# A change to a kernel

A Trainium2 kernel in Tile for eight cores. Each change is traced through the code before it is run; then its result is given, and at the end why.

## The inputs

From the reference program:

~~~python
D_MODEL = 1024
BATCH = 1
SEQ = 1024
DEPTH = 1
HEAD_DIM = 64
ATTN_WIDTH = D_MODEL // 2
N_ATTN_HEADS = ATTN_WIDTH // HEAD_DIM
N_KV_HEADS = 2
GQA_GROUP = N_ATTN_HEADS // N_KV_HEADS
KV_WIDTH = N_KV_HEADS * HEAD_DIM
N_BRANCH = 3
MLP_WIDTH = D_MODEL - ATTN_WIDTH
MLP_GROUP_DIM = 64
N_MLP_GROUPS = MLP_WIDTH // MLP_GROUP_DIM
MIX_WIDTH = ATTN_WIDTH + MLP_WIDTH
IN_SIZES = (ATTN_WIDTH, KV_WIDTH, KV_WIDTH, KV_WIDTH, KV_WIDTH, KV_WIDTH, KV_WIDTH,
            N_BRANCH * N_ATTN_HEADS, MLP_WIDTH, MLP_WIDTH)
IN_WIDTH = sum(IN_SIZES)
CMP_LEN = 32
CMP_STRIDE = 16
CMP_HIDDEN = 256
SLC_LEN = 64
SLC_TOPK = 16
WINDOW = 512
QBLK = 64
CHUNK = 128
D_FF = -(-8 * D_MODEL // (3 * 256)) * 256
ALPHA = (2.0 * DEPTH) ** 0.25
BETA = (8.0 * DEPTH) ** -0.25
LN_EPS = 1e-5
NEG = -1e30
FORCED_SCORE = 1e6
kernel_name = "hymba_nsa_gmlp_deepnorm_adaln"
_first_inputs = setup_float32
_narrow_inputs = setup_float32
~~~

The reference program's inputs, by name, type and shape, before any split over the cores:

~~~text
x: bfloat16 [1, 1024, 1024]
c: bfloat16 [1, 1024]
w_ada: bfloat16 [1, 1024, 6144]
b_ada: bfloat16 [1, 6144]
w_in: bfloat16 [1, 1024, 2328]
cmp_pos: bfloat16 [1, 2, 32, 64]
cmp_w1: bfloat16 [1, 2, 2048, 256]
cmp_w2: bfloat16 [1, 2, 256, 64]
vn_g: bfloat16 [1, 512]
vn_b: bfloat16 [1, 512]
w_s: bfloat16 [1, 8, 128, 128]
b_s: bfloat16 [1, 8, 128]
out_g: bfloat16 [1, 1024]
w_o: bfloat16 [1, 1024, 1024]
ln1_g: bfloat16 [1, 1024]
ln1_b: bfloat16 [1, 1024]
w1: bfloat16 [1, 1024, 2816]
w3: bfloat16 [1, 1024, 2816]
w2: bfloat16 [1, 2816, 1024]
ln2_g: bfloat16 [1, 1024]
ln2_b: bfloat16 [1, 1024]
~~~

## The kernel

This version passes the check below.

~~~python
from contextlib import ExitStack
import numpy as np
import ml_dtypes
import concourse.bass as bass
from concourse import libnrt, mybir
G = [list(range(8))]
BF = mybir.dt.bfloat16
F32 = mybir.dt.float32
ACT = mybir.ActivationFunctionType
ALU = mybir.AluOpType
AX = mybir.AxisListType
ALPHA = 2.0 ** 0.25
EPS = 1e-5
NEG = -1e30
P = 128
FF = 2816
NF = 22
NA = 3
def input_shard_spec():
    m = ("core_a", "core_b", "hbm")
    return {
        "x": (None, m, None),
        "c": (None, m),
        "w_ada": (None, m, None),
        "vn_g": (None, m),
        "vn_b": (None, m),
        "w_s": (None, m, None, None),
        "b_s": (None, m, None),
    }
def _aug_tables():
    pos = np.arange(1024)
    q = np.zeros((8, 4, 1024), np.float32)
    for r in range(8):
        q[r, 2:4] = 2.0 ** -(r + 1)
    k = np.zeros((2, 4, 1024), np.float32)
    k[0, 0] = 1
    k[1, 1] = 1
    k[:, 2] = (pos // 8) * 8
    k[:, 3] = pos % 8
    ce = 16 * np.arange(64) + 31
    c = np.zeros((33, 64), np.float32)
    c[2] = (ce // 8) * 8
    c[3] = ce % 8
    c[32] = 1
    return [t.astype(ml_dtypes.bfloat16) for t in (q, k, c)]
def gather_plan(parity, chip):
    phys = [libnrt.logical_to_physical_core_id(8 * chip + r, parity, trn_type="TRN2") for r in range(8)]
    root = libnrt.PhysicalAddress.from_phys(phys[0])
    return [(root, libnrt.get_dma_mask_from_physical(p, phys[0])) for p in phys]
def kernel(tc, ins, outs):
    nc = tc.nc
    out = outs[0]
    V, S, PE, GP, SP = nc.vector, nc.scalar, nc.tensor, nc.gpsimd, nc.sync
    qtab, ktab, ctab = _aug_tables()
    qtab_d = nc.inline_tensor(qtab, name="qtab")
    ktab_d = nc.inline_tensor(ktab, name="ktab")
    ctab_d = nc.inline_tensor(ctab, name="ctab")
    w_in = ins["w_in"][0].rearrange("(k p) f -> p k f", p=P)
    w1v = ins["w1"][0].rearrange("(k p) f -> p k f", p=P)
    w3v = ins["w3"][0].rearrange("(k p) f -> p k f", p=P)
    w2v = ins["w2"][0].rearrange("(k p) f -> p k f", p=P)
    es = ExitStack()
    with es:
        keep = es.enter_context(tc.sbuf_pool(name="keep", bufs=1))
        psum = es.enter_context(tc.psum_pool(name="psum", bufs=1))
        def T(pool, shape, dt, name, **kw):
            return pool.tile(list(shape), dt, name=name, **kw)
        def big(shape=(P, 1024), dt=F32):
            return T(psum, shape, dt, "big", bufs=2)
        def sm(shape, dt=F32):
            return T(psum, shape, dt, "sm", bufs=4)
        def broadcast(pairs, pat, kind):
            with tc.collective(replica_groups=G, shared_outs=[o for o, _, _ in pairs], sems=len(pairs)) as cc:
                todo = []
                for (o, i, pt), sem in zip(pairs, cc.sems):
                    inc = cc.remote_dma_broadcast_einops(o, i, remote_sem=sem, **{kind: pt or pat})
                    todo.append((sem, inc, o))
                for sem, inc, o in todo:
                    cc.wait_inc(sem, inc, acquire=[o])
        w1 = T(keep, [P, 8, FF], BF, "w1")
        w3 = T(keep, [P, 8, FF], BF, "w3")
        wo = T(keep, [P, 8, 1024], BF, "wo")
        xTm = T(keep, [P, 8, P], BF, "xTm")
        ident = T(keep, [P, P], BF, "ident")
        yall = T(keep, [P, 8, P], BF, "yall")
        ln2gr = T(keep, [1, 1024], BF, "ln2gr")
        ln2br = T(keep, [P, 1024], BF, "ln2br")
        hA = T(keep, [P, 8], F32, "hA")
        hB = T(keep, [P, 8], F32, "hB")
        g1a = T(keep, [P, 8], F32, "g1a")
        g2a = T(keep, [P, 8], F32, "g2a")
        colT = T(keep, [P, 72], F32, "colT")
        mhalf = T(keep, [P, 8], F32, "mhalf")
        onesm = T(keep, [P, P], BF, "onesm")
        negm = T(keep, [P, 1], BF, "negm")
        ones1 = T(keep, [P, P], BF, "ones1")
        dumr = T(keep, [P, 1], F32, "dumr")
        epsa = T(keep, [P, 1], F32, "epsa")
        attn_stack = ExitStack()
        attn = attn_stack.enter_context(tc.sbuf_pool(name="attn", bufs=1, side="right"))
        early_stack = ExitStack()
        early = early_stack.enter_context(tc.sbuf_pool(name="early", bufs=1))
        xT = [T(early, [P, 8, 4, P], BF, f"xT{i}") for i in range(2)]
        xs = T(early, [P, 1024], BF, "xs")
        cdup = xs
        wA = T(early, [P, 8, 256], BF, "wA")
        wAs = T(early, [P, 8, 256], BF, "wAs")
        wB = T(early, [P, 8, 259], BF, "wB")
        wad1 = T(early, [P, 2048], BF, "wad1")
        wad2 = T(early, [P, 4096], BF, "wad2")
        ccol = T(early, [P, 1], BF, "ccol")
        cT = T(early, [P, 1], BF, "cT")
        cth = T(early, [P, 1], F32, "cth")
        rows = T(early, [48, P], BF, "rows")
        rows2 = T(early, [24, P], BF, "rows2")
        modA = T(early, [P, 16], F32, "modA")
        modB = T(early, [P, 32], F32, "modB")
        modgA = T(early, [P, 8, 16], F32, "modgA")
        modgB = T(early, [P, 8, 32], F32, "modgB")
        ms1 = T(early, [P, 16], F32, "ms1")
        ms2 = T(early, [P, 32], F32, "ms2")
        sc1 = T(early, [P, 8], F32, "sc1")
        sh1 = T(early, [P, 8], BF, "sh1")
        tsc = T(early, [P, 8], F32, "tsc")
        biasA = T(early, [P, 3], F32, "biasA")
        browB = T(early, [P, 259], BF, "browB")
        cw1 = T(early, [P, 16, P], BF, "cw1")
        cw2 = T(early, [P, 2, 2, 64], BF, "cw2")
        posr = T(early, [16, P], BF, "posr")
        posT = T(early, [P, 16], F32, "posT")
        hid = T(early, [P, 64], BF, "hid")
        hida = T(early, [P, 8, 64], BF, "hida")
        hsel = T(early, [P, 4, 64], BF, "hsel")
        wsn = T(early, [P, P], BF, "wsn")
        tri01 = T(early, [P, P], BF, "tri01")
        wsT = T(attn, [P, P], BF, "wsT")
        qT = T(attn, [P, 1024], BF, "qT")
        ksT = T(attn, [P, 1024], BF, "ksT")
        kwT = T(attn, [P, 1024], BF, "kwT")
        kcT = T(attn, [P, 64], BF, "kcT")
        VV = T(attn, [P, 8, 2, 65], BF, "VV")
        vc1 = T(attn, [64, 65], BF, "vc1")
        maskd = T(attn, [P, P], BF, "maskd")
        maskdT = T(attn, [P, P], BF, "maskdT")
        maskf = T(attn, [P, P], BF, "maskf")
        maskfT = T(attn, [P, P], BF, "maskfT")
        maskc = T(attn, [P, 8, 64], BF, "maskc")
        maskcT = T(attn, [64, 1024], BF, "maskcT")
        uvg = T(attn, [P, 8, 131], BF, "uvg")
        ge = T(attn, [P, 8, P], F32, "ge")
        gate = T(attn, [P, 8, 3], F32, "gate")
        nm = T(attn, [P, 8, 2], BF, "nm")
        mc = T(attn, [P, 8], BF, "mc")
        vn = T(attn, [P, 8, 64], BF, "vn")
        sq = T(attn, [P, 8, 64], F32, "sq")
        Ym = T(attn, [P, 8, 64], F32, "Ym")
        Yc = T(attn, [P, 8, 64], F32, "Yc")
        Yn = T(attn, [P, 8, P], BF, "Yn")
        yT = T(attn, [P, 8, P], BF, "yT")
        ptc = T(attn, [64, 1024], BF, "ptc")
        outg = T(attn, [P, 1], BF, "outg")
        outgf = T(attn, [P, 1], F32, "outgf")
        bsc = T(attn, [P, 1], BF, "bsc")
        vngr = T(attn, [P, 64], BF, "vngr")
        vnbr = T(attn, [P, 64], BF, "vnbr")
        bst = T(attn, [P, 8, 6], F32, "bst")
        bmv = T(attn, [P, 8, 2], F32, "bmv")
        brs = T(attn, [P, 8], F32, "brs")
        ss = T(attn, [P, 16], F32, "ss")
        dum = T(attn, [P, 1], F32, "dum")
        ET = mybir.EngineType
        es.enter_context(tc.manual_schedule(engines={ET.PE, ET.Activation, ET.DVE, ET.SP}))
        S.dma_start(out=ccol[:], in_=ins["c"][0:1].rearrange("o t -> t o"))
        SP.dma_start(out=xs[:], in_=ins["x"][0])
        SP.dma_start(out=wad1[:], in_=ins["w_ada"][0, :, 0:2048])
        SP.dma_start(out=rows[:], in_=ins["b_ada"][0].rearrange("(k p) -> k p", p=P))
        pid = SP.partition_id()
        pidv = V.partition_id()
        off_q = pid * 64
        kvh = pid // 4
        unit_c = (pid // 2) % 2
        half = pid % 2
        def sel(t, fill, pattern, cm, base=0, op=ALU.is_ge):
            GP.affine_select(out=t, in_=t, pattern=pattern, compare_op=op, fill=fill, base=base, channel_multiplier=cm)
        V.memset(ident[:], 1.0)
        sel(ident[:], 0.0, [[-1, P]], 1, op=ALU.is_equal)
        V.memset(dum[:], 0.0)
        S.activation(dum[:], dum[:], ACT.Gelu_apprx_tanh)
        def win(dst, off):
            SP.dma_start(out=dst, in_=w_in[:, :, bass.ds(off, dst.shape[-1])])
        win(wA[:, :, 128:192], 1024 + kvh * 64)
        win(wA[:, :, 192:256], 512 + unit_c * 128 + kvh * 64)
        win(wA[:, :, 0:64], off_q)
        win(wA[:, :, 64:128], 768 + kvh * 64)
        V.memset(mhalf[:], -0.5)
        V.memset(onesm[:], 1.0 / 1024)
        V.memset(negm[:], -1.0 / 1024)
        V.memset(ones1[:], 0.0)
        V.memset(ones1[0:1], 1.0)
        V.memset(browB[:], 0.0)
        V.memset(epsa[:], EPS / ALPHA ** 2)
        eps64 = T(keep, [P, 1], F32, "eps64")
        V.memset(eps64[:], 64 * EPS)
        V.memset(maskd[:], 0.0)
        V.memset(maskdT[:], 0.0)
        V.memset(maskf[:], 0.0)
        V.memset(maskfT[:], 0.0)
        V.memset(tri01[:], 1.0)
        V.memset(maskc[:], 0.0)
        V.memset(maskcT[:], 0.0)
        def flip(src, rows_, cols):
            pt = sm([cols, rows_], BF)
            PE.transpose(pt[:], src, ident[0:rows_, 0:rows_])
            return pt
        S.activation(cth[:], ccol[:], ACT.Tanh, scale=0.5)
        V.tensor_scalar(cth[:], cth[:], 0.5, 0.5, ALU.mult, ALU.add)
        V.tensor_tensor(cT[:], cth[:], ccol[:], ALU.mult)
        ptx = sm([P, 8, P], BF)
        for k in range(8):
            PE.transpose(ptx[:, k, :], xs[:, k * P:(k + 1) * P], ident[:])
        V.tensor_copy(xTm[:, 0:4], ptx[:, 0:4])
        V.tensor_copy(xTm[:, 4:8], ptx[:, 4:8])
        pm = sm([P, 16])
        for t in range(16):
            PE.matmul(pm[:, t:t + 1], lhsT=wad1[:, t * P:(t + 1) * P], rhs=cT[:], start=True, stop=True)
        V.tensor_copy(modA[:], pm[:])
        for t in (qT, ksT, kwT, kcT):
            V.memset(t[64:128], 0.0)
        broadcast([(modgA[:], modA[:], "R p j -> S p R j"), (xT[0][:], xTm[:, 0:4], None), (xT[1][:], xTm[:, 4:8], None)],
                  "R p k t -> S p R k t", "repeat")
        pc = flip(rows[:], 48, P)
        V.tensor_copy(colT[:, 0:48], pc[:])
        def warm(n):
            pw = sm([P, 512])
            for _ in range(n):
                PE.matmul(pw[:], lhsT=ident[:], rhs=xTm[:, 0:4, :], start=True, stop=True)
        warm(14)
        sel(maskd[:], NEG, [[-1, P]], 1)
        sel(maskf[:], NEG, [[1, P]], -1, base=-1)
        sel(maskdT[:], NEG, [[1, P]], -1)
        sel(maskfT[:], NEG, [[-1, P]], 1, base=-1)
        sel(tri01[:], 0.0, [[1, P]], -1)
        sel(maskc[:], NEG, [[128, 8], [-16, 64]], 1, base=-31)
        V.memset(maskc[:, :, 63:64], NEG)
        sel(maskcT[:], NEG, [[1, 1024]], -16, base=-31)
        sel(maskcT[:], NEG, [[0, 1024]], -1, base=62)
        posv = ins["cmp_pos"][0].rearrange("c (h l) d -> c h l d", h=2)
        cw1v = ins["cmp_w1"][0].rearrange("c (h l d) f -> c h d l f", h=2, d=64)
        for hh in range(2):
            SP.dma_start(out=posr[:, 64 * hh:64 * hh + 64], in_=posv[bass.ds(unit_c, 1), hh])
        SP.dma_start(out=qT[64:68, :], in_=qtab_d[bass.ds(pid, 1), :, :])
        for i, n in enumerate(("ln1_g", "ln1_b", "ln2_g")):
            SP.dma_start(out=rows2[8 * i:8 * i + 8], in_=ins[n][0].rearrange("(k p) -> k p", p=P))
        win(wB[:, :, 0:64], 896 + kvh * 64)
        win(wB[:, :, 64:128], 1152 + kvh * 64)
        win(wB[:, :, 128:192], 1304 + off_q)
        win(wB[:, :, 192:256], 1816 + off_q)
        win(wB[:, :, 256:259], 1280 + pid * 3)
        SP.dma_start(out=ksT[64:68, :], in_=ktab_d[0])
        SP.dma_start(out=kwT[64:68, :], in_=ktab_d[1])
        for hh in range(2):
            SP.dma_start(out=cw1[64 * hh:64 * hh + 64], in_=cw1v[bass.ds(unit_c, 1), hh, :, :, bass.ds(half * 128, 128)])
        SP.dma_start(out=cw2[:], in_=ins["cmp_w2"][0].rearrange("c (h p) d -> p c h d", p=P))
        SP.dma_start(out=kcT[64:97, :], in_=ctab_d[:])
        SP.dma_start(out=wsn[:], in_=ins["w_s"][0, 0])
        SP.dma_start(out=bsc[:], in_=ins["b_s"][0].rearrange("o t -> t o"))
        SP.dma_start(out=vngr[:], in_=ins["vn_g"][0:1].broadcast_to([P, 64]))
        SP.dma_start(out=vnbr[:], in_=ins["vn_b"][0:1].broadcast_to([P, 64]))
        for hh in range(2):
            SP.dma_start(out=outg[64 * hh:64 * hh + 64], in_=ins["out_g"][0:1, bass.ds(512 * hh + off_q, 64)].rearrange("o t -> t o"))
        bulk = []
        def bulk_load(o, i, after=None):
            d = SP.dma_start(out=o, in_=i)
            dep = mybir.DependencyInfo(mybir.DependencyClass.Sync, mybir.DependencyReason.DATA)
            if len(bulk) >= 2:
                tc.add_manual_dep(d.ins, bulk[-2].ins.name, dep, reason="pace")
            if after is not None:
                tc.add_manual_dep(d.ins, after.ins.name, dep, reason="gate")
            bulk.append(d)
        bulk_load(wad2[:], ins["w_ada"][0, :, 2048:6144])
        wov = ins["w_o"][0].rearrange("(h s p) f -> h p s f", h=2, p=64)
        for hh in range(2):
            bulk_load(wo[64 * hh:64 * hh + 64], wov[hh])
        bulk_load(ln2gr[:], ins["ln2_g"][:])
        bulk_load(ln2br[:], ins["ln2_b"][0:1].broadcast_to([P, 1024]))
        GATE = 7
        for i in range(GATE):
            o = i * 256
            bulk_load(w1[:, :, o:o + 256], w1v[:, :, o:o + 256])
            bulk_load(w3[:, :, o:o + 256], w3v[:, :, o:o + 256])
        V.memset(VV[:, :, :, 64:65], 1.0)
        V.memset(vc1[:, 64:65], 1.0)
        V.tensor_reduce(ms1[:], modgA[:].rearrange("p r t -> p t r"), AX.X, ALU.add)
        V.scalar_tensor_tensor(sc1[:], ms1[:, 8:16], 1.0, colT[:, 8:16], ALU.add, ALU.add)
        V.tensor_tensor(sh1[:], ms1[:, 0:8], colT[:, 0:8], ALU.add)
        for k in range(8):
            if k % 4 == 3:
                S.activation(wAs[:, k, :], wA[:, k, :], ACT.Copy, scale=sc1[:, k:k + 1])
            else:
                V.tensor_scalar(wAs[:, k, :], wA[:, k, :], sc1[:, k:k + 1], None, ALU.mult)
        pb = sm([P, 3])
        for k in range(8):
            PE.matmul(pb[:, 0:1], lhsT=wA[:, k, 0:128], rhs=sh1[:, k:k + 1], start=(k == 0), stop=(k == 7))
        for k in range(8):
            PE.matmul(pb[:, 1:2], lhsT=wA[:, k, 128:256], rhs=sh1[:, k:k + 1], start=(k == 0), stop=(k == 7))
        for k in range(8):
            PE.matmul(pb[0:64, 2:3], lhsT=wA[:, k, 192:256], rhs=sh1[:, k:k + 1], start=(k == 0), stop=(k == 7))
        V.tensor_copy(biasA[:, 0:2], pb[:, 0:2])
        V.tensor_copy(biasA[0:64, 2:3], pb[0:64, 2:3])
        V.tensor_copy(biasA[64:128, 2:3], pb[64:128, 1:2])
        accs = {(0, 1): sm([P, 512]), (0, 0): sm([P, 512]), (1, 1): big((P, 2, 512))[:, 0, :], (1, 0): big((P, 2, 512))[:, 0, :]}
        def projA(kh, tt, hh):
            for k4 in range(4):
                k = kh * 4 + k4
                PE.matmul(accs[tt, hh][:, :], lhsT=wAs[:, k, tt * 128:tt * 128 + 128], rhs=xT[kh][:, 4 * hh:4 * hh + 4, k4, :],
                          start=(k == 0), stop=(k == 7))
        for tt in (0, 1):
            for hh in (1, 0):
                projA(0, tt, hh)
        for hh in (1, 0):
            projA(1, 0, hh)
        pp = flip(posr[:], 16, P)
        V.tensor_scalar(posT[:], pp[:], biasA[:, 2:3], None, ALU.add)
        pbb = sm([1, 259])
        for k in range(8):
            PE.matmul(pbb[:], lhsT=sh1[:, k:k + 1], rhs=wB[:, k, :], start=(k == 0), stop=(k == 7))
        for hh in (1, 0):
            projA(1, 1, hh)
        for hh in (1, 0):
            pa = accs[0, hh]
            cs = slice(hh * 512, hh * 512 + 512)
            V.tensor_scalar(qT[0:64, cs], pa[0:64], biasA[0:64, 0:1], 0.125, ALU.add, ALU.mult)
            S.activation(ksT[0:64, cs], pa[64:128], ACT.Identity, bias=biasA[64:128, 0:1])
        S.copy(browB[0:1], pbb[:])
        for k in range(8):
            V.tensor_scalar(wB[:, k, :], wB[:, k, :], sc1[:, k:k + 1], None, ALU.mult)
        V.memset(cdup[64:128, 1008:1024], 0.0)
        for hh in (1, 0):
            pa = accs[1, hh]
            cs = slice(hh * 512, hh * 512 + 512)
            S.activation(kwT[0:64, cs], pa[0:64], ACT.Identity, bias=biasA[0:64, 1:2])
            V.tensor_tensor(cdup[0:64, cs].rearrange("p (m l) -> p m l", l=16), pa[64:128].rearrange("p (m l) -> p m l", l=16),
                            posT[0:64].unsqueeze(1).to_broadcast([64, 32, 16]), ALU.add)
            lo = 0 if hh else 16
            n = 512 - lo
            V.tensor_tensor(cdup[64:128, hh * 512 + lo - 16:hh * 512 + 496].rearrange("p (m l) -> p m l", l=16),
                            pa[64:128, lo:512].rearrange("p (m l) -> p m l", l=16),
                            posT[64:128].unsqueeze(1).to_broadcast([64, n // 16, 16]), ALU.add)
        def proj_uv(j):
            pb = sm([P, 2, 131])
            for t in range(2):
                i = 2 * j + t
                PE.matmul(pb[:, t, :], lhsT=ones1[:], rhs=browB[:, 128:259], start=True, stop=False)
                for k in range(8):
                    PE.matmul(pb[:, t, :], lhsT=xT[k // 4][:, i, k % 4, :], rhs=wB[:, k, 128:259], start=False, stop=(k == 7))
            S.copy(uvg[:, 2 * j:2 * j + 2, :], pb[:])
        def proj_val(j, half):
            if half == 0:
                pvs[j] = sm([P, 4, 2, 64])
            pb = pvs[j]
            for t in (2 * half, 2 * half + 1):
                i = 4 * j + t
                PE.matmul(pb[:, t], lhsT=ones1[:], rhs=browB[:, 0:128], start=True, stop=False)
                for k in range(8):
                    PE.matmul(pb[:, t], lhsT=xT[k // 4][:, i, k % 4, :], rhs=wB[:, k, 0:128], start=False, stop=(k == 7))
            if half == 1:
                S.copy(VV[:, 4 * j:4 * j + 4, :, 0:64], pb[:])
        pvs = {}
        def branches(i):
            return ((ksT, 0), (kwT, max(0, i - 4)))
        def maxima(i, b):
            qs = slice(i * P, (i + 1) * P)
            ps = big((P, 2, 512))
            flat = ps[:].rearrange("p a b -> p (a b)")
            for bb in ((0, 1) if i < 4 else (b,)):
                kT, lo = branches(i)[bb]
                n = i + 1 - lo
                dst = ps[:, bb, :] if i < 4 else flat
                def blk(c0, c1, mk):
                    PE.matmul(dst[:, c0 * P:c1 * P], lhsT=qT[0:96, qs], rhs=kT[0:96, (lo + c0) * P:(lo + c1) * P], start=True, stop=mk is None)
                    if mk is not None:
                        PE.matmul(dst[:, c0 * P:c1 * P], lhsT=ident[:], rhs=mk[:], start=False, stop=True)
                c = 0
                if bb == 1 and i >= 4:
                    blk(0, 1, maskf)
                    c = 1
                while c < n - 1:
                    c1 = min(n - 1, (c // 4 + 1) * 4)
                    blk(c, c1, None)
                    c = c1
                blk(n - 1, n, maskd)
            if i >= 4:
                V.tensor_reduce(nm[:, i, b:b + 1], flat[:, 0:n * P], AX.X, ALU.max, negate=True)
            else:
                V.tensor_reduce(nm[:, i, :], ps[:, :, 0:(i + 1) * P], AX.X, ALU.max, negate=True)
        def max_rows(h):
            pmt = sm([P, 512])
            for kk in range(4):
                PE.matmul(pmt[64:66, kk * P:(kk + 1) * P], lhsT=nm[:, 4 * h + kk, :], rhs=ident[:], start=True, stop=True)
            S.copy(qT[64:66, h * 512:h * 512 + 512], pmt[64:66, :])
        V.tensor_scalar(outgf[:], outg[:], 8.0, None, ALU.mult)
        def gelu_half(h):
            t4 = slice(4 * h, 4 * h + 4)
            S.activation(ge[:, t4], uvg[:, t4, 0:128], ACT.Gelu_apprx_tanh)
            S.activation(gate[:, t4], uvg[:, t4, 128:131], ACT.Tanh, scale=0.5)
        def norm_stats():
            V.tensor_scalar(gate[:], gate[:], 0.5, 0.5, ALU.mult, ALU.add)
            for h in (1, 0):
                t4 = slice(4 * h, 4 * h + 4)
                for i in range(4 * h, 4 * h + 4):
                    V.bn_stats(bst[:, i, :], ge[:, i, 64:128])
                for i in range(4 * h, 4 * h + 4):
                    V.bn_aggr(bmv[:, i, :], bst[:, i, :])
                V.tensor_scalar(brs[:, t4], bmv[:, t4, 1], EPS, None, ALU.add)
                GP.tensor_tensor(brs[:, t4], brs[:, t4], mhalf[:, 0:4], ALU.pow)
        def norm_apply(h):
            t4 = slice(4 * h, 4 * h + 4)
            for i in range(4 * h, 4 * h + 4):
                V.tensor_scalar(vn[:, i, :], ge[:, i, 64:128], bmv[:, i, 0:1], brs[:, i:i + 1], ALU.subtract, ALU.mult)
            V.tensor_tensor(vn[:, t4], vn[:, t4], vngr[:].unsqueeze(1).to_broadcast([P, 4, 64]), ALU.mult)
            V.tensor_tensor(vn[:, t4], vn[:, t4], vnbr[:].unsqueeze(1).to_broadcast([P, 4, 64]), ALU.add)
        def compressed_keys():
            pk = sm([64, 2, 64])
            for hf in range(2):
                PE.matmul(pk[:, 0, :], lhsT=cw2[:, 0, hf, :], rhs=hsel[:, hf, :], start=(hf == 0), stop=(hf == 1))
            for hf in range(2):
                PE.matmul(pk[:, 1, :], lhsT=hsel[:, 2 + hf, :], rhs=cw2[:, 1, hf, :], start=(hf == 0), stop=(hf == 1))
            V.tensor_copy(kcT[0:64, :], pk[:, 0, :])
            V.tensor_copy(vc1[:, 0:64], pk[:, 1, :])
        def pick_hidden():
            V.tensor_copy(hsel[:], hida[:, bass.ds((pidv // 4) * 4, 4), :])
        def compressed_max():
            pcs = sm([P, 8, 64])
            for i in range(8):
                PE.matmul(pcs[:, i, :], lhsT=qT[:, i * P:(i + 1) * P], rhs=kcT[:], start=True, stop=False)
                PE.matmul(pcs[:, i, :], lhsT=ident[:], rhs=maskc[:, i, :], start=False, stop=True)
            V.tensor_reduce(mc[:], pcs[:], AX.X, ALU.max, negate=True)
        def compressed_rows():
            for hh in range(2):
                pmt = sm([P, 512])
                for kk in range(4):
                    i = hh * 4 + kk
                    PE.matmul(pmt[96:97, kk * P:(kk + 1) * P], lhsT=mc[:, i:i + 1], rhs=ident[:], start=True, stop=True)
                S.copy(qT[96:97, hh * 512:hh * 512 + 512], pmt[96:97, :])
        def compressed_scores():
            pst = big()
            for hh in range(2):
                cs = slice(hh * 512, hh * 512 + 512)
                PE.matmul(pst[0:64, cs], lhsT=kcT[:], rhs=qT[:, cs], start=True, stop=False)
                PE.matmul(pst[0:64, cs], lhsT=ident[0:64, 0:64], rhs=maskcT[:, cs], start=False, stop=True)
            S.activation(ptc[:], pst[0:64, :], ACT.Exp)
        coc = T(attn, [P, 8], F32, "coc")
        def compressed_values():
            sel(gate[:, 0, 0:1], 0.0, [[0, 1]], 1, base=-31)
            for hh in range(2):
                t4 = slice(hh * 4, hh * 4 + 4)
                poc = sm([P, 4, 65])
                for kk in range(4):
                    i = hh * 4 + kk
                    PE.matmul(poc[:, kk, :], lhsT=ptc[:, i * P:(i + 1) * P], rhs=vc1[:], start=True, stop=True)
                V.reciprocal(coc[:, t4], poc[:, :, 64])
                V.tensor_tensor(coc[:, t4], coc[:, t4], gate[:, t4, 0], ALU.mult)
                V.tensor_tensor(Yc[:, t4], poc[:, :, 0:64], coc[:, t4].unsqueeze(2).to_broadcast([P, 4, 64]), ALU.mult)
        def mod2_columns():
            V.tensor_reduce(ms2[:], modgB[:].rearrange("p r t -> p t r"), AX.X, ALU.add)
            V.tensor_tensor(ms2[:], ms2[:], colT[:, 16:48], ALU.add)
            V.tensor_scalar(g1a[:], ms2[:, 0:8], 1.0, 1.0 / ALPHA, ALU.add, ALU.mult)
            V.tensor_scalar(g2a[:], ms2[:, 24:32], 1.0, 1.0 / ALPHA, ALU.add, ALU.mult)
            V.tensor_scalar(tsc[:], ms2[:, 16:24], 1.0, None, ALU.add)
            V.tensor_tensor(hA[:], colT[:, 48:56], tsc[:], ALU.mult)
            V.tensor_tensor(hB[:], colT[:, 56:64], tsc[:], ALU.mult)
            V.tensor_tensor(hB[:], hB[:], ms2[:, 8:16], ALU.add)
        def scoresT(unit):
            i, bs = unit
            qs = slice(i * P, (i + 1) * P)
            ps = big((P, 2, 512) if len(bs) == 2 else (P, 1024))
            pt = T(attn, [P, 2, 512] if len(bs) == 2 else [P, 1024], BF, "pt", bufs=4)
            for b in bs:
                kT, lo = branches(i)[b]
                n = i + 1 - lo
                dst = ps[:, b, :] if len(bs) == 2 else ps
                for c in range(n):
                    mk = maskdT if c == n - 1 else (maskfT if b == 1 and i >= 4 and c == 0 else None)
                    sl = slice(c * P, (c + 1) * P)
                    PE.matmul(dst[:, sl], lhsT=kT[0:96, (lo + c) * P:(lo + c + 1) * P], rhs=qT[0:96, qs], start=True, stop=mk is None)
                    if mk is not None:
                        PE.matmul(dst[:, sl], lhsT=ident[:], rhs=mk[:], start=False, stop=True)
            if len(bs) == 2:
                S.activation(pt[:, :, 0:(i + 1) * P], ps[:, :, 0:(i + 1) * P], ACT.Exp)
            else:
                S.activation(pt[:, 0:n * P], ps[:, 0:n * P], ACT.Exp)
            return pt
        pos_ = {}
        def weigh(unit, pt):
            i, bs = unit
            if i // 2 not in pos_:
                pos_[i // 2] = sm([P, 2, 2, 65])
            po = pos_[i // 2]
            for b in bs:
                lo = branches(i)[b][1]
                n = i + 1 - lo
                src = pt[:, b, :] if len(bs) == 2 else pt
                for c in range(n):
                    PE.matmul(po[:, i % 2, b, :], lhsT=src[:, c * P:(c + 1) * P], rhs=VV[:, lo + c, b, :], start=(c == 0), stop=(c == n - 1))
        def mix(j, last=False):
            po = pos_[j]
            t2 = slice(2 * j, 2 * j + 2)
            co = T(attn, [P, 2, 2], F32, "co", bufs=2)
            V.reciprocal(co[:], po[:, :, :, 64])
            V.tensor_tensor(co[:], co[:], gate[:, t2, 1:3], ALU.mult)
            for b in range(2):
                for kk in range(2):
                    y = Yc[:, 2 * j + kk]
                    V.scalar_tensor_tensor(y, po[:, kk, b, 0:64], co[:, kk, b:b + 1], y, ALU.mult, ALU.add)
            pr = T(attn, [P, 2, 64], F32, "pr", bufs=2)
            if last:
                for kk in range(2):
                    S.activation(pr[:, kk], Yc[:, 2 * j + kk], ACT.Square, accum_out=ss[:, 2 * j + kk:2 * j + kk + 1])
                S.activation(ss[:, t2], ss[:, t2], ACT.Abs_reciprocal_sqrt, bias=eps64[:])
            else:
                V.tensor_tensor(pr[:], Yc[:, t2], Yc[:, t2], ALU.mult)
                V.tensor_reduce(ss[:, t2], pr[:], AX.X, ALU.add)
                V.tensor_scalar(ss[:, t2], ss[:, t2], 64 * EPS, None, ALU.add)
                GP.tensor_tensor(ss[:, t2], ss[:, t2], mhalf[:, 0:2], ALU.pow)
        def yn(j):
            t2 = slice(2 * j, 2 * j + 2)
            V.tensor_tensor(Yn[:, t2, 0:64], Yc[:, t2], ss[:, t2].unsqueeze(2).to_broadcast([P, 2, 64]), ALU.mult)
        def flip_y(j, *engs):
            py = sm([P, 2, P], BF)
            for kk in range(2):
                PE.transpose(py[:, kk, :], Yn[:, 2 * j + kk, :], ident[:])
            n = 2 // len(engs)
            for q, eng in enumerate(engs):
                dst, src = yT[:, 2 * j + q * n:2 * j + q * n + n], py[:, q * n:q * n + n]
                if eng is S:
                    S.activation(dst, src, ACT.Copy, scale=outgf[:])
                else:
                    V.tensor_scalar(dst, src, outgf[:], None, ALU.mult)
        def spatial():
            pg = sm([P, 8, 64])
            PE.matmul(pg[:], lhsT=wsT[:], rhs=vn[:], start=True, stop=True)
            V.scalar_tensor_tensor(Ym[:], pg[:], bsc[:], ge[:, :, 0:64], ALU.add, ALU.mult)
            GP.tensor_tensor(sq[:], Ym[:], Ym[:], ALU.mult)
        def spatial_norm():
            V.tensor_reduce(ss[:, 8:16], sq[:], AX.X, ALU.add)
            V.tensor_scalar(ss[:, 8:16], ss[:, 8:16], 64 * EPS, None, ALU.add)
            GP.tensor_tensor(ss[:, 8:16], ss[:, 8:16], mhalf[:], ALU.pow)
        def spatial_out():
            GP.tensor_tensor(Yn[:, :, 64:128], Ym[:], ss[:, 8:16].unsqueeze(2).to_broadcast([P, 8, 64]), ALU.mult)
        def compress_unit():
            ph = sm([P, 64])
            cv = cdup[:].rearrange("p (m l) -> p m l", l=16)
            for l in range(16):
                PE.matmul(ph[:], lhsT=cw1[:, l, :], rhs=cv[:, :, l], start=(l == 0), stop=(l == 15))
            S.activation(hid[:], ph[:], ACT.Gelu_apprx_tanh)
            broadcast([(hida[:], hid[:], None)], "R p n -> S p R n", "repeat")
        def second_modulation():
            pm2 = sm([P, 32])
            for t in range(32):
                PE.matmul(pm2[:, t:t + 1], lhsT=wad2[:, t * P:(t + 1) * P], rhs=cT[:], start=True, stop=True)
            V.tensor_copy(modB[:], pm2[:])
            broadcast([(modgB[:], modB[:], None)], "R p j -> S p R j", "repeat")
            pw = flip(wsn[:], P, P)
            V.tensor_tensor(wsT[:], pw[:], tri01[:], ALU.mult)
            pl = flip(rows2[:], 24, P)
            V.tensor_copy(colT[:, 48:72], pl[:])
        units = []
        for i in range(7, -1, -1):
            units += [(i, (0, 1))] if i < 4 else [(i, (0,)), (i, (1,))]
        pts = {}
        def U(u):
            pts[u] = scoresT(units[u])
        def W(u):
            weigh(units[u], pts.pop(u))
        proj_uv(3)
        maxima(7, 0)
        proj_uv(2)
        compress_unit()
        maxima(7, 1)
        maxima(6, 0)
        proj_uv(1)
        maxima(6, 1)
        maxima(5, 0)
        proj_uv(0)
        gelu_half(1)
        gelu_half(0)
        S.activation(dum[:], dum[:], ACT.Exp)
        maxima(5, 1)
        maxima(4, 0)
        pick_hidden()
        maxima(4, 1)
        proj_val(1, 0)
        second_modulation()
        max_rows(1)
        proj_val(1, 1)
        compressed_keys()
        U(0)
        compressed_max()
        norm_stats()
        proj_val(0, 0)
        U(1)
        maxima(3, 0)
        norm_apply(1)
        proj_val(0, 1)
        compressed_rows()
        U(2)
        W(0)
        norm_apply(0)
        compressed_scores()
        W(1)
        maxima(2, 0)
        U(3)
        spatial()
        W(2)
        compressed_values()
        maxima(1, 0)
        U(4)
        W(3)
        maxima(0, 0)
        spatial_norm()
        U(5)
        W(4)
        max_rows(0)
        mix(3)
        U(6)
        W(5)
        U(7)
        spatial_out()
        W(6)
        U(8)
        W(7)
        U(9)
        yn(3)
        W(8)
        mix(2)
        U(10)
        W(9)
        U(11)
        S.activation(dumr[:], epsa[:], ACT.Abs_reciprocal_sqrt)
        W(10)
        mix(1, True)
        flip_y(3, S)
        yn(2)
        W(11)
        mix(0, True)
        flip_y(2, S)
        yn(1)
        warm(2)
        flip_y(1, V)
        yn(0)
        warm(2)
        flip_y(0, V, S)
        warm(6)
        broadcast([(yall[:], yT[:], None)], "R p S t -> S p R t", "rearrange")
        early_stack.close()
        late = early_stack.enter_context(tc.sbuf_pool(name="late", bufs=1))
        w2 = T(late, [P, NF, 1024], BF, "w2")
        attn_stack.close()
        ffn = attn_stack.enter_context(tc.sbuf_pool(name="ffn", bufs=1, side="right"))
        zT = T(ffn, [P, 8, P], BF, "zT")
        zq = T(ffn, [P, 8, P], BF, "zq")
        zA = T(ffn, [P, 8, 130], BF, "zA")
        pms = big((P, 2, 512))
        pmean, pe2 = pms[:, 0, 0:P], pms[:, 1, 0:P]
        first = None
        mod2_columns()
        V.tensor_copy(zA[:, :, 128], hA[:])
        V.tensor_copy(zA[:, :, 129], hB[:])
        def stat1(o):
            PE.matmul(pmean, lhsT=onesm[:], rhs=zT[:, o, :], start=(o == 0), stop=(o == 7))
            PE.matmul(pe2, lhsT=onesm[:], rhs=zq[:, o, :], start=(o == 0), stop=(o == 7))
        for o in range(8):
            px = sm([P, P])
            for r in range(8):
                m = PE.matmul(px[:], lhsT=wo[:, r, o * P:(o + 1) * P], rhs=yall[:, r, :], start=(r == 0), stop=(r == 7))
                first = first or m
            V.scalar_tensor_tensor(zT[:, o, :], px[:], g1a[:, o:o + 1], xTm[:, o, :], ALU.mult, ALU.add)
            S.activation(zq[:, o, :], zT[:, o, :], ACT.Square)
            V.tensor_scalar(zA[:, o, 0:P], zT[:, o, :], hA[:, o:o + 1], None, ALU.mult)
            if o > 1:
                stat1(o - 2)
        stat1(6)
        pabs = [big((P, 2, 512))]
        def early(j, b, k):
            j0 = j % NA
            PE.matmul(pabs[-1][:, b, j0 * 130:j0 * 130 + 130], lhsT=(w1, w3)[b][:, k, j * P:(j + 1) * P], rhs=zA[:, k, :], start=(k == 0), stop=(k == 7))
        def early_rest(js):
            for j in js:
                for b in range(2):
                    for k in range(8):
                        early(j, b, k)
        for b in range(2):
            for k in range(7):
                early(0, b, k)
        stat1(7)
        for b in range(2):
            early(0, b, 7)
        early_rest(range(1, NA))
        for i in range(GATE, 11):
            o = i * 256
            bulk_load(w1[:, :, o:o + 256], w1v[:, :, o:o + 256], after=first if i == GATE else None)
            bulk_load(w3[:, :, o:o + 256], w3v[:, :, o:o + 256], after=first if i == GATE else None)
        for o in (0, 512, 256, 768):
            bulk_load(w2[:, :, o:o + 256], w2v[:, :, o:o + 256])
        var = T(ffn, [P, P], F32, "var")
        mb = T(ffn, [P, P], BF, "mb")
        rsb = T(ffn, [P, P], BF, "rsb")
        S.activation(var[:], pmean, ACT.Square)
        S.activation(mb[:], pmean, ACT.Copy, scale=-1.0)
        V.tensor_tensor(var[:], pe2, var[:], ALU.subtract)
        S.activation(rsb[:], var[:], ACT.Abs_reciprocal_sqrt, bias=epsa[:])
        zc = T(ffn, [P, 8, P], BF, "zc")
        h2 = T(ffn, [P, 8, P], BF, "h2")
        x1 = T(ffn, [P, 8, P], BF, "x1")
        V.tensor_tensor(zc[:], zT[:], mb[:].unsqueeze(1).to_broadcast([P, 8, P]), ALU.add)
        for hh in range(2):
            t4 = slice(4 * hh, 4 * hh + 4)
            V.tensor_tensor(zc[:, t4], zc[:, t4], rsb[:].unsqueeze(1).to_broadcast([P, 4, P]), ALU.mult)
            for k in range(4 * hh, 4 * hh + 4):
                if k % 4 == 3:
                    S.activation(h2[:, k, :], zc[:, k, :], ACT.Identity, scale=hA[:, k:k + 1], bias=hB[:, k:k + 1])
                else:
                    V.tensor_scalar(h2[:, k, :], zc[:, k, :], hA[:, k:k + 1], hB[:, k:k + 1], ALU.mult, ALU.add)
        gT = T(ffn, [P, NF, P], BF, "gT")
        pabs.append(big((P, 2, 512)))
        early_rest(range(NA, 2 * NA))
        for e in range(2):
            cor = T(ffn, [P, 2, NA, 2], F32, "cor", bufs=2)
            ta = T(ffn, [P, 2, NA, P], F32, "ta", bufs=2)
            sga = T(ffn, [P, NA, P], F32, "sga", bufs=2)
            pabv = pabs[e][:, :, 0:NA * 130].rearrange("p b (j n) -> p b j n", n=130)
            V.tensor_copy(cor[:], pabv[:, :, :, 128:130])
            for b in range(2):
                for j in range(NA):
                    V.scalar_tensor_tensor(ta[:, b, j], mb[:], cor[:, b, j, 0:1], pabv[:, b, j, 0:P], ALU.mult, ALU.add)
            for b in range(2):
                V.tensor_tensor(ta[:, b], ta[:, b], rsb[:].unsqueeze(1).to_broadcast([P, NA, P]), ALU.mult)
                for j in range(NA):
                    if b == 0:
                        S.activation(sga[:, j], ta[:, 0, j], ACT.Silu, bias=cor[:, 0, j, 1:2])
                    else:
                        V.scalar_tensor_tensor(gT[:, e * NA + j], ta[:, 1, j], cor[:, 1, j, 1:2], sga[:, j], ALU.add, ALU.mult)
        for f0 in range(2 * NA, NF, 4):
            n = min(4, NF - f0)
            pab = big((P, 2, 512))
            for j in range(n):
                for w_, b in ((w1, 0), (w3, 1)):
                    for k in range(8):
                        PE.matmul(pab[:, b, j * P:(j + 1) * P], lhsT=w_[:, k, (f0 + j) * P:(f0 + j + 1) * P], rhs=h2[:, k, :], start=(k == 0), stop=(k == 7))
            sg = T(ffn, [P, 512], F32, "sg", bufs=2)
            S.activation(sg[:, 0:n * P], pab[:, 0, 0:n * P], ACT.Silu)
            V.tensor_tensor(gT[:, f0:f0 + n, :].rearrange("p a b -> p (a b)"), sg[:, 0:n * P], pab[:, 1, 0:n * P], ALU.mult)
            if f0 == 2 * NA:
                for k in range(8):
                    GP.tensor_scalar(x1[:, k, :], zc[:, k, :], colT[:, 48 + k:49 + k], colT[:, 56 + k:57 + k], ALU.mult, ALU.add)
        S.activation(dumr[:], epsa[:], ACT.Abs_reciprocal_sqrt)
        z2 = T(ffn, [P, 8, P], BF, "z2")
        z2q = T(ffn, [P, 8, P], BF, "z2q")
        zg = T(ffn, [P, 8, P], BF, "zg")
        pst, po = big((P, 512)), big((P, 1024))
        pmc, pec = pst[:, 0:1], pst[:, 1:2]
        pmr = []
        order = [0, 4, 1, 5, 2, 6, 3, 7]
        pfs = {}
        def pf(o):
            if o not in pfs:
                pfs[o] = sm([P, P])
            return pfs[o][:]
        def ff2(o, f0, f1):
            for f in range(f0, f1):
                PE.matmul(pf(o), lhsT=w2[:, f, o * P:(o + 1) * P], rhs=gT[:, f, :], start=(f == 0), stop=(f == NF - 1))
        def post(o):
            V.scalar_tensor_tensor(z2[:, o, :], pf(o), g2a[:, o:o + 1], x1[:, o, :], ALU.mult, ALU.add)
            S.activation(z2q[:, o, :], z2[:, o, :], ACT.Square)
            V.tensor_scalar(zg[:, o, :], z2[:, o, :], colT[:, 64 + o:65 + o], None, ALU.mult)
        def stats(j, o):
            if not pmr:
                pmr.append(sm([1, P]))
            PE.matmul(pmr[0][:], lhsT=negm[:], rhs=z2[:, o, :], start=(j == 0), stop=(j == 7))
            PE.matmul(pmc, lhsT=z2[:, o, :], rhs=onesm[:, 0:1], start=(j == 0), stop=False)
            PE.matmul(pec, lhsT=z2q[:, o, :], rhs=onesm[:, 0:1], start=False, stop=(j == 7))
            PE.matmul(po[:, o * P:(o + 1) * P], lhsT=zg[:, o, :], rhs=ident[:], start=(o % 4 == 0), stop=False)
        ff2(0, 0, 18)
        ff2(4, 0, 18)
        ff2(0, 18, NF)
        post(0)
        ff2(4, 18, NF)
        post(4)
        for j in range(2, 8):
            o = order[j]
            ff2(o, 0, NF)
            post(o)
            stats(j - 2, order[j - 2])
        stats(6, order[6])
        stats(7, order[7])
        mrow = T(ffn, [1, P], BF, "mrow")
        mcol = T(ffn, [P, 1], F32, "mcol")
        e2 = T(ffn, [P, 1], F32, "e2")
        nvar = T(ffn, [P, 1], F32, "nvar")
        rcol = T(ffn, [P, 1], F32, "rcol")
        S.copy(mrow[:], pmr[0][:])
        V.tensor_copy(mcol[:], pmc)
        V.tensor_scalar(e2[:], pec, EPS / ALPHA ** 2, None, ALU.add)
        V.scalar_tensor_tensor(nvar[:], pmc, mcol[:], e2[:], ALU.mult, ALU.subtract)
        S.activation(rcol[:], nvar[:], ACT.Abs_reciprocal_sqrt)
        for hh in range(2):
            cs = slice(hh * 512, hh * 512 + 512)
            PE.matmul(po[:, cs], lhsT=mrow[:], rhs=ln2gr[0:1, cs], start=False, stop=True)
        ob = T(ffn, [P, 1024], BF, "ob")
        pieces = [slice(0, 256), slice(256, 640), slice(640, 1024)]
        oall = [w1[:, :, cs] for cs in pieces]
        near, far = slice(1, 4), slice(4, 8)
        for cs in pieces:
            V.scalar_tensor_tensor(ob[:, cs], po[:, cs], rcol[:], ln2br[:, cs], ALU.mult, ALU.add)
        dest = out[0].rearrange("(r p) f -> p r f", p=P)
        for cs in (slice(0, 256), slice(256, 1024)):
            SP.dma_start(out=out[0][0:P, cs], in_=ob[:, cs])
        with tc.collective(replica_groups=G, shared_outs=oall, sems=6, alternate_barrier_sems=True) as cc:
            for arm in tc.SwitchCoreId([mybir.EngineType.Pool], n=512):
                plan = gather_plan(arm.node_id_4 & 1, arm.logical // 8)
                rank = arm.logical % 8
                root, mask = plan[rank]
                if rank:
                    for h, cs in enumerate(pieces):
                        cc.remote_dma(oall[h][:, rank, :], ob[:, cs], remote_sem=cc.sems[2 * h + rank // 4],
                                      pid=root.pnc, routing_id=root.rid, dma_engine_mask=mask)
                else:
                    cc.wait_entry_barrier(synchronizes=oall)
                    for h in range(3):
                        for g, ranks in enumerate((near, far)):
                            cc.wait_inc(cc.sems[2 * h + g], sum(m.bit_count() for _, m in plan[ranks]), acquire=[oall[h][:, ranks, :]])
        for h, cs in enumerate(pieces):
            for ranks in ((slice(1, 8),) if h == 2 else (near, far)):
                SP.dma_start(out=dest[:, ranks, cs], in_=oall[h][:, ranks, :])
        attn_stack.close()
        early_stack.close()
~~~

## The check

Each version is built for the chip and then run in the instruction-level simulator with its race detector on. The run must end, and the outputs must be finite and agree with the reference within bounds. A version can fail by a data race, a semaphore race, a deadlock, NaN or inf, wrong values, a read of memory that it has not written, or a refusal by the build. The simulator fills memory that was never written with NaN and refuses most reads of bytes that still belong to an earlier tile. Tile gives a tile its slot at its first write; tiles of one tag take their slots in the order in which the code first writes them, while other ready work may be reordered; a deadlock over slots is found when the kernel is built.

## Change 1, to the kernel above

~~~diff
--- before.py
+++ after.py
@@ -370,7 +370,7 @@
             return ((ksT, 0), (kwT, max(0, i - 4)))
         def maxima(i, b):
             qs = slice(i * P, (i + 1) * P)
-            ps = big((P, 2, 512))
+            ps = sm((P, 2, 256)) if i < 2 else big((P, 2, 512))
             flat = ps[:].rearrange("p a b -> p (a b)")
             for bb in ((0, 1) if i < 4 else (b,)):
                 kT, lo = branches(i)[bb]
@@ -393,11 +393,10 @@
                 V.tensor_reduce(nm[:, i, b:b + 1], flat[:, 0:n * P], AX.X, ALU.max, negate=True)
             else:
                 V.tensor_reduce(nm[:, i, :], ps[:, :, 0:(i + 1) * P], AX.X, ALU.max, negate=True)
-        def max_rows(h):
-            pmt = sm([P, 512])
-            for kk in range(4):
-                PE.matmul(pmt[64:66, kk * P:(kk + 1) * P], lhsT=nm[:, 4 * h + kk, :], rhs=ident[:], start=True, stop=True)
-            S.copy(qT[64:66, h * 512:h * 512 + 512], pmt[64:66, :])
+        def max_row(i):
+            pmt = sm([P, P])
+            PE.matmul(pmt[64:66, :], lhsT=nm[:, i, :], rhs=ident[:], start=True, stop=True)
+            S.copy(qT[64:66, i * P:(i + 1) * P], pmt[64:66, :])
         V.tensor_scalar(outgf[:], outg[:], 8.0, None, ALU.mult)
         def gelu_half(h):
             t4 = slice(4 * h, 4 * h + 4)
@@ -416,9 +415,9 @@
         def norm_apply(h):
             t4 = slice(4 * h, 4 * h + 4)
             for i in range(4 * h, 4 * h + 4):
-                V.tensor_scalar(vn[:, i, :], ge[:, i, 64:128], bmv[:, i, 0:1], brs[:, i:i + 1], ALU.subtract, ALU.mult)
-            V.tensor_tensor(vn[:, t4], vn[:, t4], vngr[:].unsqueeze(1).to_broadcast([P, 4, 64]), ALU.mult)
-            V.tensor_tensor(vn[:, t4], vn[:, t4], vnbr[:].unsqueeze(1).to_broadcast([P, 4, 64]), ALU.add)
+                GP.tensor_scalar(vn[:, i, :], ge[:, i, 64:128], bmv[:, i, 0:1], brs[:, i:i + 1], ALU.subtract, ALU.mult)
+            GP.tensor_tensor(vn[:, t4], vn[:, t4], vngr[:].unsqueeze(1).to_broadcast([P, 4, 64]), ALU.mult)
+            GP.tensor_tensor(vn[:, t4], vn[:, t4], vnbr[:].unsqueeze(1).to_broadcast([P, 4, 64]), ALU.add)
         def compressed_keys():
             pk = sm([64, 2, 64])
             for hf in range(2):
@@ -473,7 +472,7 @@
         def scoresT(unit):
             i, bs = unit
             qs = slice(i * P, (i + 1) * P)
-            ps = big((P, 2, 512) if len(bs) == 2 else (P, 1024))
+            ps = sm((P, 2, 256)) if i < 2 else big((P, 2, 512) if len(bs) == 2 else (P, 1024))
             pt = T(attn, [P, 2, 512] if len(bs) == 2 else [P, 1024], BF, "pt", bufs=4)
             for b in bs:
                 kT, lo = branches(i)[b]
@@ -573,70 +572,76 @@
         def W(u):
             weigh(units[u], pts.pop(u))
         proj_uv(3)
+        proj_uv(2)
+        gelu_half(1)
+        proj_uv(1)
         maxima(7, 0)
-        proj_uv(2)
         compress_unit()
+        proj_uv(0)
+        gelu_half(0)
+        S.activation(dum[:], dum[:], ACT.Exp)
         maxima(7, 1)
         maxima(6, 0)
-        proj_uv(1)
+        max_row(7)
+        proj_val(1, 0)
+        U(0)
         maxima(6, 1)
+        norm_stats()
+        norm_apply(1)
+        norm_apply(0)
+        proj_val(1, 1)
+        U(1)
+        max_row(6)
         maxima(5, 0)
-        proj_uv(0)
-        gelu_half(1)
-        gelu_half(0)
-        S.activation(dum[:], dum[:], ACT.Exp)
+        proj_val(0, 0)
+        U(2)
         maxima(5, 1)
+        pick_hidden()
+        proj_val(0, 1)
+        compressed_keys()
+        U(3)
+        max_row(5)
+        compressed_max()
         maxima(4, 0)
-        pick_hidden()
+        W(0)
+        U(4)
         maxima(4, 1)
-        proj_val(1, 0)
+        W(1)
+        compressed_rows()
+        U(5)
+        max_row(4)
+        spatial()
+        compressed_scores()
+        W(2)
+        maxima(3, 0)
+        W(3)
+        compressed_values()
+        U(6)
+        maxima(2, 0)
+        mix(3)
+        max_row(3)
         second_modulation()
-        max_rows(1)
-        proj_val(1, 1)
-        compressed_keys()
-        U(0)
-        compressed_max()
-        norm_stats()
-        proj_val(0, 0)
-        U(1)
-        maxima(3, 0)
-        norm_apply(1)
-        proj_val(0, 1)
-        compressed_rows()
-        U(2)
-        W(0)
-        norm_apply(0)
-        compressed_scores()
-        W(1)
-        maxima(2, 0)
-        U(3)
-        spatial()
-        W(2)
-        compressed_values()
+        U(7)
         maxima(1, 0)
-        U(4)
-        W(3)
         maxima(0, 0)
+        W(4)
+        max_row(2)
         spatial_norm()
-        U(5)
-        W(4)
-        max_rows(0)
-        mix(3)
-        U(6)
         W(5)
-        U(7)
-        spatial_out()
+        U(8)
+        max_row(1)
+        max_row(0)
         W(6)
-        U(8)
+        U(9)
         W(7)
-        U(9)
+        U(10)
+        mix(2)
         yn(3)
-        W(8)
-        mix(2)
-        U(10)
-        W(9)
         U(11)
         S.activation(dumr[:], epsa[:], ACT.Abs_reciprocal_sqrt)
+        W(8)
+        spatial_out()
+        W(9)
         W(10)
         mix(1, True)
         flip_y(3, S)
~~~

### Trace

1. The diff, in order.
 - `maxima`: `ps` comes from tag "sm" with shape (P, 2, 256) when i < 2, else from "big".
 - `max_rows(h)` becomes `max_row(i)`: a [P, P] "sm" tile and one copy into `qT[64:66, i*P:(i+1)*P]`.
 - `norm_apply`: three instruction kinds move from V to GP; operands `vn`, `ge`, `bmv`, `brs`, `vngr`, `vnbr`.
 - `scoresT`: `ps` from "sm" when i < 2.
 - The call list is reordered: `proj_uv`, `gelu_half`, `maxima`, `max_row`, `proj_val`, `U`, `W`, `spatial`, `compressed_*`, `mix`, `second_modulation` and others. No function is dropped except `max_rows`.

2. PSUM shapes. `sm((P, 2, 256))` in F32 is 2 × 256 × 4 = 2048 bytes, one bank. "sm" with 4 slots is 4 banks and "big" with 2 slots of 4096 bytes is 4, so the total stays at 8. For i = 1, `ps[:, bb, :]` is 256 columns and `dst[:, c0*P:c1*P]` reaches 2 × 128 = 256, inside. For i = 0 it reaches 128. The reduce reads `ps[:, :, 0:(i+1)*P]`, which is written for both bb, and `flat` is not read for i < 4.

3. Do the two halves of that bank now disturb each other's accumulation? The Trainium skill's PSUM page states that a `first_mm` matmul clears the bits of the whole bank on the written quadrants, but not the data. In `maxima(1, 0)` the order is: blk(0,1) start and stop; blk(1,2,maskd) start, then the identity matmul with start=False; then the same for bb = 1. Each masked group ends before the next start in that bank. In `scoresT`, likewise, each chunk's mask matmul follows its own start directly. The sums survive.

4. `max_row` before `U`. Does each `U` find rows 64 and 65 filled for its own query block? Units: 0,1 → i=7; 2,3 → 6; 4,5 → 5; 6,7 → 4; 8 → 3; 9 → 2; 10 → 1; 11 → 0.
 - i=7: `maxima(7,0)`, `maxima(7,1)`, `max_row(7)`, `U(0)`.
 - i=6: both maxima, then `max_row(6)` after `U(1)` and before `U(2)`.
 - i=5: `max_row(5)` stands between `U(3)` and `U(4)`.
 - i=4: `max_row(4)` after `U(5)`, before `U(6)`.
 - i=3: `max_row(3)` before `U(8)`; i=2: `max_row(2)` before `U(9)`; i=1 and 0 before `U(10)` and `U(11)`.
 Each follows its `nm` column's two writes. Order holds.

5. The opposite direction: `maxima(i, b)` needs rows 64:66 of its own columns still zero. It reads only `qT[0:96, qs]`, and `max_row(i)` runs after both branches of that i. `compressed_max` reads all 128 rows while blocks 7, 6 and 5 already hold maxima; `kcT` rows 64 and 65 come from `ctab` rows 0 and 1, which are zero, so finite values add nothing. Row 96 is written by `compressed_rows` only after `compressed_max`, and before `compressed_scores`.

6. Slots of "pt", 4. U0 to U3 make 4 live; W(0) comes before U(4); W(1) before U(5); W(2) and W(3) before U(6), giving 3, then U(7) 4; W(4), W(5) before U(8), 3; W(6), U(9), W(7), U(10) stays at 3; U(11) makes 4 with 8 to 11 live. Never a fifth.

7. Slots of "sm", 4. `pvs[1]` is held from `proj_val(1,0)` to `proj_val(1,1)`, with only "big" users between. `pvs[0]` spans `U(2)` and `maxima(5,1)`, also "big". `pos_[3]` spans W(0) to `mix(3)`, beside short tiles of `compressed_rows`, `max_row(4)`, `spatial` and `compressed_values`, each released by an evacuation before anything later needs the held one. `pos_[2]` spans W(4) to `mix(2)`; `pos_[1]` and `pos_[0]` overlap near the end, two slots. No cycle shows.

8. `norm_apply` on GP. All operands are in SBUF, which the Trainium skill's GPSIMD page requires, since that engine has no PSUM access. The pointer scalars `bmv` and `brs` are written in `norm_stats`, called just before. `norm_stats` reads `ge[:, t4]` and `gate`, filled by `gelu_half(1)` after `proj_uv(3)` and `proj_uv(2)`, and `gelu_half(0)` after `proj_uv(1)` and `proj_uv(0)`. `vn` therefore has both halves written before `spatial`. Cross-engine waits come from Tile's access tracking.

9. Compressed path: `compress_unit` precedes `pick_hidden`, which precedes `compressed_keys`; `vc1` and `kcT` are filled before `compressed_max`. `compressed_values` follows `compressed_scores`, and `mix(3)` follows it, so `Yc` is ready. The collective order stays: first modulation with xT, `hida`, `modgB`, `yall`.

10. `spatial` against its stationary operand. It runs `PE.matmul(pg[:], lhsT=wsT[:], rhs=vn[:], start=True, stop=True)`. Who writes `wsT`? It is declared as `wsT = T(attn, [P, P], BF, "wsT")`, which writes nothing. `SP.dma_start(out=wsn[:], in_=ins["w_s"][0, 0])` fills `wsn`, another tile. The only writer is inside `second_modulation`: `pw = flip(wsn[:], P, P)`, then `V.tensor_tensor(wsT[:], pw[:], tri01[:], ALU.mult)`.

11. Old order: `second_modulation()` came after `proj_val(1, 0)`, well before `spatial()`. New order: `max_row(4)`, `spatial()`, `compressed_scores()`, `W(2)`, `maxima(3, 0)`, `W(3)`, `compressed_values()`, `U(6)`, `maxima(2, 0)`, `mix(3)`, `max_row(3)`, `second_modulation()`. Could another call write `wsT` earlier? The initial memsets cover, among others, masks, `ident`, `mhalf`, `VV`, `vc1`, `qT`, `ksT`, `kwT`, `kcT` and `browB`; `wsT` is in none of them. Could the schedule move the write ahead of the read? PE and DVE are under `manual_schedule`, and the traced order makes the later write a write after a read, so it must follow. The matmul reads a tile that has no written byte, and that has not had its first write and so no slot either.

12. Remaining places. `colT[:, 48:72]` and `modgB`, also filled in or through `second_modulation`, are read only in `mod2_columns` and later, so those reads stay behind their writes. `spatial_norm` and `spatial_out` precede `flip_y(3, S)`, so `Yn[:, :, 64:128]` is filled in time. `yn(3)` follows `mix(3)`. These close.

13. Weighing. The slots, banks and `qT` rows hold up. One fault is certain on every schedule: `spatial` consumes `wsT` before its only writer runs. The forecast is a failure as a read of memory never written, met before any NaN it would spread could be judged. A smaller possibility is that the build itself objects to the tile having no slot at that read.

Verdict before the run: it reads memory that it has not written, or goes out of bounds (chance of passing: 3 in 100).

### Result

The version read memory that it had not written, or went out of bounds.

~~~text
concourse.bass_interp.WorkerFailure: Worker process crashed during simulation: 1 (exit code 1), 2 (exit code 1), 3 (exit code 1), 4 (exit code 1), 5 (exit code 1), 6 (exit code 1), 7 (exit code 1), 8 (exit code 1)
Worker 1 raised RuntimeError: Attempt to read data for sbuf tensor wsT_158 (id: 58) accessed memory that's uninitialized
(The other workers' errors are in this exception's `raised`, and on stderr.)
~~~

## Trying a fix

Steps 10 and 11 found it: the message's "sbuf tensor wsT_158" is the `wsT` that `spatial` takes as `lhsT` before `second_modulation` writes it. A repair can supply that write earlier; splitting off its two lines leaves the modulation and its broadcast where the change put them.

~~~diff
--- before.py
+++ after.py
@@ -560,8 +560,9 @@
             V.tensor_copy(modB[:], pm2[:])
             broadcast([(modgB[:], modB[:], None)], "R p j -> S p R j", "repeat")
+            pl = flip(rows2[:], 24, P)
+            V.tensor_copy(colT[:, 48:72], pl[:])
+        def spatial_weights():
             pw = flip(wsn[:], P, P)
             V.tensor_tensor(wsT[:], pw[:], tri01[:], ALU.mult)
-            pl = flip(rows2[:], 24, P)
-            V.tensor_copy(colT[:, 48:72], pl[:])
         units = []
         for i in range(7, -1, -1):
@@ -591,4 +592,5 @@
         norm_apply(0)
         proj_val(1, 1)
+        spatial_weights()
         U(1)
         max_row(6)
~~~

`wsT` now gets its whole [P, P] write before `U(1)`, well ahead of `spatial`; `wsn` and `tri01` are filled before that. The extra "sm" tile appears when only `pvs[1]` may still await its copy, so four slots suffice. `modgB` and `colT[:, 48:72]` still precede `mod2_columns`. What remains is a fault hidden behind the crash, in the Pool `norm_apply`, the small score tiles or the late `modgB` broadcast; the order and counts show none. Chance of passing: 88 in 100.

The patched version passed the check.

The pass confirms the cause. `wsT` is now written in code order before `spatial` reads it, which cures the fault, though the patched version was not run on a chip. Nothing of the change is given up: the new order, the Pool `norm_apply` and the late `modgB` broadcast all stay. The two lines could also stand at the head of `spatial`, just before its matmul; that placement was not run.

## Why change 1 failed

The deciding rule is Tile's own: it derives dependences from the order in which the code writes and reads a tile, so a reader placed first makes the later write wait for it. In the original kernel `second_modulation()` followed `proj_val(1, 0)`, ahead of `spatial()`, and that order alone protected the lines. A chip would be harmed: leftover SBUF contents would serve as weights and flow through `Ym` and `Yn` into the output.

The trace in hindsight. Steps 10 and 11 decided it: a search for every writer of `wsT`, followed by comparing the positions of the two calls.

Step 4 errs in a detail that does not touch its order: for i below 4 one `tensor_reduce` fills both `nm` columns, and only for i of 4 and above are there two writes, one for each column.

Step 13 left open that the build might object first; the result settles this, since the simulator was reached and reported the read.

The patched version keeps the rest of the reordering, so its pass also bears out, for the simulator, the slot counts of steps 6 and 7, the `qT` order of steps 4 and 5 and the Pool operands of step 8. It has one "sm" tile moved to an earlier place, between `proj_val(1, 1)` and `U(1)`.

To carry over. When calls are reordered, list every tile that a moved helper writes, including those unrelated to its name, as `second_modulation` writes `wsT`, and check that each reader still comes after it in code order, because Tile turns a reader placed first into a write-after-read instead of reporting it.
